# A change to a kernel

A Trainium2 kernel in raw Bass. Each change is traced through the code before it is run; then its result is given, and at the end why.

## The inputs

From the reference program:

~~~python
D_MODEL = 1024
BATCH = 1
SEQ = 256
DEPTH = 2
HEAD_DIM = 64
ROPE_THETA = 10000.0
EPS = 1e-6
SWA_WIDTH = D_MODEL // 2
SWA_Q_HEADS = SWA_WIDTH // HEAD_DIM
SWA_KV_HEADS = SWA_Q_HEADS // 4
SWA_GROUP = SWA_Q_HEADS // SWA_KV_HEADS
WINDOW = 128
BLOCK = 128
DIFF_V_DIM = 2 * HEAD_DIM
DIFF_WIDTH = D_MODEL - SWA_WIDTH
DIFF_HEADS = DIFF_WIDTH // DIFF_V_DIM
MIX_WIDTH = SWA_WIDTH + DIFF_WIDTH
COL_QA = SWA_Q_HEADS * HEAD_DIM
COL_KA = SWA_KV_HEADS * HEAD_DIM
COL_VA = SWA_KV_HEADS * HEAD_DIM
COL_QD = DIFF_HEADS * 2 * HEAD_DIM
COL_KD = DIFF_HEADS * 2 * HEAD_DIM
COL_VD = DIFF_HEADS * DIFF_V_DIM
IN_COLS = COL_QA + COL_KA + COL_VA + COL_QD + COL_KD + COL_VD
SPLITS = [COL_QA, COL_QA + COL_KA, COL_QA + COL_KA + COL_VA,
          COL_QA + COL_KA + COL_VA + COL_QD,
          COL_QA + COL_KA + COL_VA + COL_QD + COL_KD]
D_FF = 3584
N_EXPERTS = 8
TOP_K = 2
MOE_ROWS = 256
N_DENSE = (DEPTH + 1) // 2
N_MOE = DEPTH // 2
N_MOD = 6
def setup_inputs(seed: int = 0) -> dict:
    key = jax.random.key(seed)
    ks = jax.random.split(key, 24)
    f32 = jnp.float32
    nrm = lambda k, shape, s: jax.random.normal(k, shape, f32) * s
    D, F, E = D_MODEL, D_FF, N_EXPERTS
    return {
        "x": nrm(ks[0], (BATCH, SEQ, D), 1.0),
        "c": nrm(ks[1], (BATCH, D), 1.0),
        "positions": jnp.broadcast_to(jnp.arange(SEQ, dtype=jnp.int32)[None, :], (BATCH, SEQ)),
        "ada_w": nrm(ks[2], (DEPTH, D, N_MOD * D), D ** -0.5),
        "ada_b": nrm(ks[3], (DEPTH, N_MOD * D), 0.02),
        "norm_mix_g": 1.0 + nrm(ks[4], (DEPTH, D), 0.02),
        "norm_ffn_g": 1.0 + nrm(ks[5], (DEPTH, D), 0.02),
        "w_in": nrm(ks[6], (DEPTH, D, IN_COLS), D ** -0.5),
        "w_out": nrm(ks[7], (DEPTH, MIX_WIDTH, D), MIX_WIDTH ** -0.5),
        "sink": nrm(ks[8], (DEPTH, SWA_Q_HEADS), 0.5),
        "lam_q1": nrm(ks[9], (DEPTH, HEAD_DIM), 0.1),
        "lam_k1": nrm(ks[10], (DEPTH, HEAD_DIM), 0.1),
        "lam_q2": nrm(ks[11], (DEPTH, HEAD_DIM), 0.1),
        "lam_k2": nrm(ks[12], (DEPTH, HEAD_DIM), 0.1),
        "subln_g": 1.0 + nrm(ks[13], (DEPTH, DIFF_V_DIM), 0.02),
        "ffn_w_gate": nrm(ks[14], (N_DENSE, D, F), D ** -0.5),
        "ffn_w_up": nrm(ks[15], (N_DENSE, D, F), D ** -0.5),
        "ffn_w_down": nrm(ks[16], (N_DENSE, F, D), F ** -0.5),
        "router_w": nrm(ks[17], (N_MOE, D, E), D ** -0.5),
        "moe_w_gate": nrm(ks[18], (N_MOE, E, D, F), D ** -0.5),
        "moe_w_up": nrm(ks[19], (N_MOE, E, D, F), D ** -0.5),
        "moe_w_down": nrm(ks[20], (N_MOE, E, F, D), F ** -0.5),
        "final_g": 1.0 + nrm(ks[21], (D,), 0.02),
    }
def setup_inputs(seed=0):
    import zlib
    import numpy as np
    out = dict(_drawn_inputs(seed))
    spreads = {}
    factors = {'norm_mix_g': 2.72,
     'sink': 64.0,
     'lam_q1': 4.274,
     'lam_q2': 2.974,
     'subln_g': 3.343,
     'final_g': 7.581}
    for name, (base, spread) in spreads.items():
        noise = np.random.default_rng([zlib.crc32(name.encode()), seed]).standard_normal(out[name].shape)
        drawn = base * np.exp(spread * noise) if base else spread * noise
        out[name] = __import__('jax').numpy.asarray(drawn.astype(out[name].dtype))
    for name, factor in factors.items():
        out[name] = (out[name] * factor).astype(out[name].dtype)
    return out
~~~

## The kernel

This version passes the check below. Parts that the changes do not touch are left out, as marked.

~~~python
import collections
import math
from contextlib import ExitStack
import numpy as np
import concourse.bass as bass
from concourse import mybir
ALU = mybir.AluOpType
ACT = mybir.ActivationFunctionType
AX_X = mybir.AxisListType.X
F32 = mybir.dt.float32
F32R = mybir.dt.float32r
I32 = mybir.dt.int32
U32 = mybir.dt.uint32
P = 128
D = 1024
SEQ = 256
DEPTH = 2
NT = SEQ // P
KD = D // P
HEAD = 64
# ... lines 21 to 30 left out
N_EXP = 8
# ... lines 32 to 55 left out
IN_ORDER = [(0, 0), (1, 0), (0, 1), (1, 1)] + [(c, t) for c in range(2, IN_CHUNKS) for t in range(NT)]
IN_BANK = [0, 1, 2, 3, 4, 5, 6, 7, 0, 1]
OUT_ORDER = [(0, 0), (1, 0), (0, 1), (1, 1)]
OUT_BANK = {(0, 0): 2, (1, 0): 4, (0, 1): 3, (1, 1): 5}
# ... lines 60 to 65 left out
NPH = 4
WIDE = (1024, 1024, 1024, 512)
HU = 256
GU_CHUNKS = (4, 4, 4, 2)
DOWN_CHUNKS = (2, 2, 2, 1)
RAWS = 9
# ... lines 72 to 79 stand in the diff
SLOT_BASE = [sum(SLOT_CAP[:s]) for s in range(N_EXP)]
# ... lines 81 to 104 stand in the diff
    for g, chunk in enumerate(chunk_order()):
        if g == ROWS_FROM:
            queue.remove(ROWS_BUF)
# ... lines 108 to 110 left out
        plan[chunk] = (g, b, loads[b], before[b])
        before[b] = g
    return plan, before[ROWS_BUF]
CHUNK_PLAN, ROWS_FREE = plan_chunks()
N_CHUNKS = len(CHUNK_PLAN)
OVER_ORDER = ([("gu", 0, i) for i in range(4)] + [("gu", 1, i) for i in range(4)] + [("down", 0, i) for i in range(2)]
              + [("gu", 2, i) for i in range(4)] + [("down", 1, i) for i in range(2)]
              + [("gu", 3, i) for i in range(2)] + [("down", 2, i) for i in range(2)] + [("down", 3, 0)])
OVER_CHUNKS = len(OVER_ORDER)
OVER_RING = 8
STORED = [16 * sum(STORES[c] for passes in SLOT_PASSES[:s] for c in passes) for s in range(N_EXP)]
LAST_BANK = (0, 2, 3, 4)
# ... lines 123 to 125 left out
def pair(i):
    return (i + 4) % 8
Signals = collections.namedtuple(
# ... lines 129 to 135 stand in the diff
        return 32 * CHUNK_PLAN[(chunk[0], self.s, *chunk[1:])][2]
    def used(self, *chunk):
# ... lines 138 to 144 stand in the diff
        p = OVER_ORDER.index(chunk)
        per = len(range(p % OVER_RING, OVER_CHUNKS, OVER_RING))
        return self.s * (32 * per) + 32 * (p // OVER_RING + 1)
    def used(self, *chunk):
        return self.s * OVER_CHUNKS + (OVER_ORDER.index(chunk) + 1)
# ... lines 150 to 169 left out
        for slot in SPARE:
            holder[slot] = ("parts", IN_BASE[layer] + IN_PARTS)
        one, two = (last + 1) % RING, (last + 2) % RING
        for slot, (of, n) in zip((one, two) + SPARE + (one, two, last, one), ADA_LATER[layer]):
# ... lines 174 to 184 left out
    for (of, n), slot in zip(ADA_DENSE, ADA_DENSE_SLOT):
# ... lines 186 to 189 left out
def build(nc, x_in, c_in, positions, inv_freq, ada_w, ada_b, mix_g, ffn_g, w_in, w_out, sink,
# ... lines 191 to 193 left out
    with ExitStack() as ctx:
# ... lines 195 to 199 left out
        def place(name, shape, dtype, at=None):
            words = int(np.prod(shape[1:]))
            size = words * 4
            return nc.alloc_sbuf_tensor_at(name, shape, dtype, offset=region(size) if at is None else at)
# ... lines 204 to 207 left out
        at = region(2 * CH * 4)
# ... lines 209 to 211 left out
        spare = {slot: raw[r] for slot, r in zip(SPARE, (3, 5))}
        yg = place("y_rows", [P, 2, NT, D], F32, at_raw + ROWS_BUF * CH * 4)
        qk = place("qk", [P, NT, QK_TILES * P], F32, at)
        qkT = place("qkT", [P, QK_TILES, SEQ], F32, at + NT * QK_TILES * P * 4)
        x = place("x", [P, NT, D], F32)
        xn = place("xn", [P, NT, D], F32)
# ... lines 218 to 225 stand in the diff
        m_sgX = place("m_sgX", [P, HU], F32, at + 2048)
        m_actX = place("m_actX", [P, HU], F32, at + 3072)
        maTX = place("m_actTX", [P, 2, P], F32, at + 4096)
        ysbX = place("ysbX", [P, HU], F32, at + 5120)
# ... lines 230 to 232 left out
        at = at_work = region(17 * 1024)
# ... lines 234 to 249 left out
        aTl = place("actT_lo", [P, 2, 2, P], F32R, at + 6144)
        m_sg = place("m_sg", [P, 4, HU], F32, at)
        m_act = place("m_act", [P, 4, HU], F32, at + 4 * HU * 4)
# ... lines 253 to 261 stand in the diff
        before = place("before", [P, P], F32)
        at_mask = region(NT * SEQ * 4)
        mask = place("mask", [P, NT, SEQ], F32, at_mask)
# ... lines 265 to 282 left out
        A = place("A", [P, DEPTH, 2, KD], F32)
# ... lines 284 to 310 left out
        dest_f = place("dest_f", [P, NT, 2], F32)
# ... lines 312 to 318 left out
        pickT = place("pickT", [P, NT, P], F32, at_mask)
# ... lines 320 to 325 left out
        count = over_gate("count", [P, N_EXP])
        key = over_gate("key", [P, N_EXP])
        above = over_gate("above", [P, N_EXP, N_EXP])
        order = over_gate("order", [P, N_EXP])
# ... lines 330 to 347 left out
        rel = over_gate("rel", [P, NT, 2])
# ... lines 349 to 355 left out
        ps = ctx.enter_context(nc.psum_tensor("ps", [P, 8, 512], F32))
# ... lines 357 to 361 left out
        bias_loaded, table_ready = sem("bias_loaded"), sem("table_ready")
# ... lines 363 to 386 left out
        y_last, y_got, y_early, half_sq = sem("y_last"), sem("y_got"), sem("y_early"), sem("half_sq")
# ... lines 388 to 390 left out
        main = signals("m_", m_loaded)
        over = signals("o_", [sem(f"o_loaded{i}") for i in range(OVER_RING)])
        pick_last, turned_pick, pick_copied, last_ps = (
            sem("pick_last"), sem("turned_pick"), sem("pick_copied"), sem("last_ps"))
# ... lines 395 to 427 left out
        def gu_view(t, n):
            return t[:].rearrange("p (k g n) -> p k g n", g=2, n=WIDE[n])
# ... lines 430 to 439 stand in the diff
        def turn_bank(i, one_bank):
            return ps[:, 6, (i % 2) * 2 * P:(i % 2) * 2 * P + 2 * P] if one_bank else ps[:, 6 + i % 2, 0:2 * P]
# ... lines 442 to 448 left out
        def copied(n, i):
# ... lines 450 to 480 left out
        def _(sp):
# ... lines 482 to 492 left out
            def load(name, dst, src):
                slot, holder, _ = plan[name]
                free(holder)
                sp.dma_start(dst, src).then_inc(w_loaded[slot], 16)
            def ada(chunks):
                for layer, n in chunks:
                    slot = plan[("ada", layer, n)][0]
# ... lines 500 to 513 left out
            def columns_in(layer):
                for c in range(IN_CHUNKS) if layer else range(2, IN_CHUNKS):
                    n = 512 if c < IN_CHUNKS - 1 else 256
                    slot = plan[("in", layer, c)][0]
                    load(("in", layer, c), W[:, slot, 0:KD * n].rearrange("p (k n) -> p k n", k=KD),
                         in_v[layer, :, :, 512 * c:512 * c + n])
            def columns_out(layer, c):
                slot = plan[("out", layer, c)][0]
# ... lines 522 to 573 left out
            def overflow():
                with sp.Fori(0, MAX_OVER) as o:
                    used = sp.value_load(table[0:1, 1, bass.ds(o, 1)], min_val=0, max_val=1)
                    with sp.If(used > 0):
                        e = sp.value_load(table[0:1, 0, bass.ds(o + N_EXP, 1)], min_val=0, max_val=N_EXP - 1)
                        z = OverSlot(o)
                        for p, (kind, n, i) in enumerate(OVER_ORDER):
                            if p < OVER_RING:
                                sp.wait_ge(main.used, ROWS_FROM)
                            else:
                                sp.wait_ge(over.used, z.used(*OVER_ORDER[p - OVER_RING]))
                            load_chunk(z, over, e, kind, n, i)
                        sp.wait_ge(over.used, z.used(*OVER_ORDER[-1]))
                        sp.wait_ge(over.stored, o * 80 + 64)
                        sp.dma_start(over_mark[0:1, :], inv_freq[0:1, 0:1]).then_inc(over.stored, 16)
# ... lines 589 to 690 left out
        def _(act):
# ... lines 692 to 697 left out
            def high(q, wslot, hslot, off, n, loaded, freed):
# ... lines 699 to 701 left out
                act.activation(halves(hslot)[0][:, off:off + n], W[:, wslot, off:off + n],
                               ACT.Copy).then_inc(hi_done, 1)
# ... lines 704 to 706 left out
            def square(n, i):
                done, first, step = ((x_loaded, 16 * NT, 0), (x_mixed, 2, 2), (x_ffn, 2, 2), (x_mixed, 6, 2))[n]
                t = tiles_of(n)[i]
                act.wait_ge(done, first + i * step)
                act.activation(xn[:, t, :], x[:, t, :], ACT.Square, accum_out=ssq[:, t:t + 1]).then_inc(sq_done, 1)
# ... lines 712 to 717 left out
            def turned_high(n, i):
# ... lines 719 to 721 left out
                else:
                    act.wait_ge(tr_copied, copied(n, i))
                    src = tmp_part(i)
                act.activation(token_part(hTh, i), src, ACT.Copy).then_inc(tr_hi, 1)
            def lead_turned_high(p):
                i = LEAD_UNITS[p]
                act.wait_ge(tr_copied, p + 1)
                act.activation(token_part(hTh, i), tmp_part(p), ACT.Copy).then_inc(tr_hi, 1)
            def lead_high(c, h):
                q, wslot, hslot, off, n, freed = list(straight_parts("in", 0, c))[h]
                act.wait_ge(half_loaded if h else w_loaded[2], 16 * c + 16)
                act.activation(halves(hslot)[0][:, off:off + n], W[:, wslot, off:off + n],
                               ACT.Copy).then_inc(hi_done, 1)
# ... lines 735 to 737 left out
            def attention(layer):
                for m in range(0, QK_TILES // 2, 2):
                    act.wait_ge(qkT_ps, 7 * layer + m + 1)
                    act.activation(qkT[:, 2 * m:2 * m + 2, :], ps[:, 2, :].rearrange("p (m n) -> p m n", m=2),
                                   ACT.Copy).then_inc(qkT_even, 1)
                for j in range(PAIRS + 2):
# ... lines 744 to 750 left out
                    if j >= 2:
                        for i in range(2 * j - 4, 2 * j - 2):
# ... lines 753 to 757 left out
                            act.activation(PT[:, par, 0:n, :], ps[:, 3, 0:n * P].rearrange("p (k n) -> p k n", k=n),
                                           ACT.Copy).then_inc(pt_done, 1)
# ... lines 760 to 775 left out
            def dense():
                base, nu = FF_BASE[0], 4
                part = lambda b, i: high_part(base, plan["dense"], b, i)
                def silu(b, i):
                    if i < nu - 1:
                        act.wait_ge(gu_ps, b * (nu - 1) + (i + 1))
                    else:
                        act.wait_ge(parts_used, b * PARTS + (base + 4))
                    act.activation(sg[:, i % 2, :], ps[:, 4 + i % 2, 0:HB], ACT.Silu).then_inc(silu_done, 1)
                def turned(b, i, one_bank):
                    act.wait_ge(at_ps, b * nu + (i + 1))
                    act.activation(aTh[:, i % 2, :, :], turn_bank(i, one_bank).rearrange("p (k n) -> p k n", k=2),
                                   ACT.Copy).then_inc(at_hi, 1)
# ... lines 789 to 826 left out
                n = SLOT_CAP[LAST]
                act.dma_start(y_rows[SLOT_BASE[LAST]:, :].rearrange("(s p) n -> p s n", p=n),
                              fing[0:n, :].unsqueeze(1).broadcast_to(
                                  [n, 1 + MAX_OVER * OVER_CAP // n, D])).then_inc(rows_filled, 16)
# ... lines 831 to 833 left out
                last()
            def silu(sig, z, n):
# ... lines 836 to 898 stand in the diff
                        store_rows(over, z, lambda r, n, cols: y_over[bass.ds(o, 1), r:r + n, cols].rearrange(
# ... lines 900 to 911 stand in the diff
            act.activation(cosF[:, :, 0, :], arg[:, 1], ACT.Sin).then_inc(sin_done, 1)
            act.activation(cosF[:, :, 1, :], arg[:, 1], ACT.Sin).then_inc(sin_done, 1)
# ... lines 914 to 944 left out
            act.activation(rwhl[:, :, 0, :], rw[:], ACT.Copy).then_inc(rw_hi, 1)
# ... lines 946 to 981 left out
        def _(dve):
            step = Count(dve_step)
            def then(instruction):
                dve.wait_ge(dve_step, step.mark(instruction))
# ... lines 986 to 1033 left out
            def columns():
                dve.wait_ge(vec_ps, 1)
                then(dve.tensor_copy(vcols[:], ps[:, 3, 0:VECS]))
                dve.tensor_copy(c_rep[:], vcols[:, 0:KD].unsqueeze(2).broadcast_to([P, KD, 32])).then_inc(vec_cols, 1)
            def mod_round(layer, r):
                dve.wait_ge(ada_used, ADA_CHUNKS * layer + 4 * r + 4)
                dve.wait_ge(bias_loaded, 192 if layer else 64)
                bank = 7 if (layer, r) == (1, 0) else 2
                dve.tensor_tensor(modrow[:, r, :], ps[:, bank, :], modrow[:, r, :], ALU.add).then_inc(mod_ready, 1)
            def lead_round(n):
                rows, block, cols = lead_block(n)
                s, a = LEAD[n]
                dve.wait_ge(ada_used, n + 1)
                dve.tensor_copy(block, rows).then_inc(mod_ready if n == 3 else lead_mod, 1)
# ... lines 1048 to 1124 left out
            def rope(layer, c, t):
# ... lines 1126 to 1135 left out
                bank = ps[:, IN_BANK[j], :]
# ... lines 1137 to 1162 left out
            def maxima(layer, j):
                u, par, q, m, t = PAIRS * layer + j, j % 2, j % 4, pair(2 * j), j // 4
                dve.wait_ge(s_ps, u + 1)
                rows = score_rows(par)
# ... lines 1167 to 1253 left out
            def dense():
                base, nu = FF_BASE[0], 4
                part = lambda b, i: low_part(base, b, i)
                def gated(b, i):
                    dve.wait_ge(silu_done, b * nu + (i + 1))
                    dve.tensor_tensor(act_sb[:, i % 2, :], sg[:, i % 2, :], ps[:, 4 + i % 2, HB:2 * HB],
                                      ALU.mult).then_inc(act_done, 1)
                def turned(b, i, one_bank):
# ... lines 1262 to 1314 left out
            def picks(pick_rel, n, between):
                for t in range(NT):
                    i = dve.tensor_scalar(pick[:, t, 0:n], iota_row[:, 0:n], pick_rel[:, t, 0:1], None, ALU.is_equal)
                between(i)
                for t in range(NT):
                    i = dve.scalar_tensor_tensor(out=pick[:, t, 0:n], in0=iota_row[:, 0:n],
# ... lines 1321 to 1367 stand in the diff
                        picks(over_rel, OVER_CAP, half_picked).then_inc(over.pick, 1)
                        dve.wait_ge(over.pick, o + 1)
                        dve.tensor_scalar(over_rel[:], over_rel[:], -float(OVER_CAP), None, ALU.add).then_inc(over_less, 1)
                        dve.wait_ge(over_less, o + 1)
                        for n in range(NPH):
                            gated(over, z, n)
                        dve.wait_ge(main.stored, STORED[LAST])
                        output_rows(over, z).then_inc(over.y, 1)
                        dve.wait_ge(over.stored, o * 80 + 80)
                        dve.memset(over_end[:], 0.0)
            def gates_of_rows():
                dve.wait_ge(gate_ff, 8 * 16 * DEPTH)
                for h in range(2):
                    rows = slice(HEAD * h, HEAD * h + HEAD)
                    dve.tensor_copy(gate2[rows, :], gate[rows, 1, 512 * h:512 * h + 512])
                for q in range(4):
                    rows = slice(32 * q, 32 * q + 32)
                    i = dve.tensor_copy(gateX[rows, :], gate[rows, 1, HU * q:HU * q + HU])
                then(i)
# ... lines 1387 to 1411 stand in the diff
                    for r in range(2):
                        then(dve.scalar_tensor_tensor(out=x[:, t, :], in0=yg[:, r, t, :], scalar=w_before[:, t, r:r + 1],
                                                      in1=x[:, t, :], op0=ALU.mult, op1=ALU.add))
            def last_slot():
                for i in range(2 * NT):
# ... lines 1417 to 1419 left out
                    dve.tensor_tensor(x[:, t, cols], x[:, t, cols], ps[:, LAST_BANK[i], :], ALU.add).then_inc(moe_done, 1)
# ... lines 1421 to 1454 left out
            def places():
# ... lines 1456 to 1465 left out
                i.then_inc(main.pick, 1)
            def shares():
                dve.wait_ge(gap_exp, 1)
                then(dve.tensor_scalar(den2[:], edl[:], 1.0, None, ALU.add))
                then(dve.reciprocal(w12[:, 0, :], den2[:]))
                then(dve.tensor_tensor(w12[:, 1, :], w12[:, 0, :], edl[:], ALU.mult))
            def rows_of_tokens():
# ... lines 1473 to 1511 left out
                dve.tensor_copy(dest[:], dest_f[:].rearrange("p t r -> p (t r)")).then_inc(dest_ready, 1)
            def expert_table():
# ... lines 1514 to 1527 left out
                dve.tensor_copy(table[:], tabf[:]).then_inc(table_ready, 1)
            def split_weights():
                then(dve.tensor_scalar(row_last[:], dest_f[:], -float(SLOT_BASE[LAST]), None, ALU.add))
                then(dve.tensor_scalar(in_last[:], row_last[:], -0.5, None, ALU.is_gt))
                then(dve.scalar_tensor_tensor(out=in_last[:], in0=row_last[:], scalar=SLOT_CAP[LAST] - 0.5,
                                              in1=in_last[:], op0=ALU.is_lt, op1=ALU.mult))
                then(dve.tensor_tensor(w_last[:], in_last[:], w12[:].rearrange("p r t -> p t r"), ALU.mult))
                then(dve.tensor_tensor(w_before[:], w12[:].rearrange("p r t -> p t r"), w_last[:], ALU.subtract))
                for r, to in enumerate((pickw, pickw2)):
                    for t in range(NT):
                        for h in range(2):
                            i = dve.tensor_scalar(to[:, t, HEAD * h:HEAD * h + HEAD], iota_row[:, 0:HEAD],
                                                  row_last[:, t, r:r + 1], w_last[:, t, r:r + 1],
                                                  ALU.is_equal, ALU.mult)
                then(i)
                dve.tensor_tensor(pickw[:], pickw[:], pickw2[:], ALU.add).then_inc(pick_last, 1)
# ... lines 1544 to 1657 left out
        def _(pe):
# ... lines 1659 to 1730 left out
            def project(kind, layer, c, t, ks=range(KD)):
# ... lines 1732 to 1735 left out
                bank = OUT_BANK[(c, t)] if kind == "out" else IN_BANK[IN_ORDER.index((c, t))]
# ... lines 1737 to 1752 left out
            def attention(layer):
# ... lines 1754 to 1765 left out
                def scores_of(j):
# ... lines 1767 to 1769 left out
                    for e in range(2):
                        m = pair(2 * j + e)
                        for h in range(2):
# ... lines 1773 to 1776 left out
                            rows = slice(HEAD * h, HEAD * h + HEAD)
# ... lines 1778 to 1790 left out
                def values(i):
# ... lines 1792 to 1795 left out
                    for h in range(2 if m < 4 else 1):
                        width = HEAD if m < 4 else P
                        col = (m // 2) * HEAD if m < 4 else P + (m - 4) * P
# ... lines 1799 to 1849 left out
            def down(i, ns, b, is_first, is_last=False):
# ... lines 1851 to 1937 left out
            def positions_of():
                pe.wait_ge(chosen_ready, 2)
                at = [slice(i * N_EXP, i * N_EXP + N_EXP) for i in range(3)]
                pe.matmul(ps[:, 5, at[0]], before[:], chosen[:, 0, :], start=True, stop=True)
                for i, first in ((1, ones), (2, ones)):
                    pe.matmul(ps[:, 5, at[i]], first[:], chosen[:, 0, :], start=True, stop=False)
# ... lines 1944 to 1955 stand in the diff
                per = CH // (2 * WIDE[n])
                parts = [(c, b) for b in range(2 if n < NPH - 1 else 1) for c in z.passes if c != "X"]
                parts += [("X", 0)] if "X" in z.passes else []
                for i in range(GU_CHUNKS[n]):
                    buffer = z.buffer("gu", n, i)
                    pe.wait_ge(sig.loaded[buffer], z.loaded("gu", n, i))
# ... lines 1962 to 1970 stand in the diff
                        w = WIDE[n] // 4 if c == "X" else HU
                        for kk in range(per):
                            k = per * i + kk
                            for q in range(4):
                                g, at32 = q // parts32, r + 32 * (q % parts32)
# ... lines 1976 to 1991 stand in the diff
                            m_act[:, 2 * (c == "B") + q // 2, (q % 2) * P:(q % 2) * P + P])
# ... lines 1993 to 2007 stand in the diff
                                stationary = maT[:, c == "B", 2 * i + j % 2, HEAD * (j // 2):HEAD * (j // 2) + HEAD]
                            elif n < NPH - 1:
                                stationary = maTX[:, q % 2, 32 * (q // 2):32 * (q // 2) + 32]
                            else:
# ... lines 2012 to 2054 stand in the diff
                        for n in range(1, NPH):
                            unit_sums(over, z, n)
                            down_sums(over, z, n - 1)
                            turn_units(over, z, n)
# ... lines 2059 to 2076 stand in the diff
            pe.transpose(ps[:, 3, 0:VECS], vecrows[:], ident[0:VECS, 0:VECS]).then_inc(vec_ps, 1)
            pe.wait_ge(vec_cols, 1)
            lead_chunk(0)
# ... lines 2080 to 2157 left out
~~~

## The check

Each version is built for the chip and then run in the instruction-level simulator with its race detector on. The run must end, and the outputs must be finite and agree with the reference within bounds. A version can fail by a data race, a semaphore race, a deadlock, NaN or inf, wrong values, a read of memory that it has not written, or a refusal by the build. The simulator fills memory that was never written with NaN and refuses most reads of bytes that still belong to an earlier tile. The race detector takes semaphore waits and drains, with what follows from them, as order. Queue order serves between TensorE's matmuls and transposes, except in the row-tile case below; on another engine it does not order a compute instruction's write after an earlier compute instruction's read, whatever the distance. It also counts as data races, when nothing orders them, two engines on one PSUM bank and 32-partition quadrant, reads included; two matmuls from different row tiles of one tiling mode into one bank and quadrant; and two Pool instructions in which different Q7 cores both read or both write the same 16 partitions, the cores being counted from each operand's start partition. A wait on an engine's compute instruction covers its earlier compute instructions. Most reads of SBUF or PSUM bytes last written under another tensor's name are refused, padding included.

## Change 1, to the kernel above

~~~diff
--- before.py
+++ after.py
@@ -72,8 +72,9 @@
 FIRST_USE = (0, 1, 3, 5, 2, 4, 6, 7, 8)
 ROWS_BUF = 8
 ROWS_FROM = 147
-SLOT_RANK = (0, 4, 5, 1, 6, 3, 2, 7)
-SLOT_PASSES = ("AX", "A", "A", "ABX", "A", "AX", "AB", "A")
+SLOT_RANK = (0, 1, 6, 3, 7, 2, 4, 5)
+SLOT_PASSES = ("A", "ABX", "X", "AX", "X", "AB", "A", "A")
+GROUPS = ((0,), (1, 2), (3, 4), (5, 6), (7,))
 OVER_PASSES = "AB"
 PASS_ROWS = {"A": 64, "B": 64, "X": 32}
 SLOT_CAP = [sum(PASS_ROWS[c] for c in passes) for passes in SLOT_PASSES]
@@ -81,24 +82,37 @@
 OVER_BASE = sum(SLOT_CAP)
 OVER_CAP = 128
 LAST = N_EXP - 1
-MOST = max(SLOT_CAP)
+GROUP_OF = [j for j, group in enumerate(GROUPS) for s in group]
+GROUP_CAP = [sum(SLOT_CAP[s] for s in group) for group in GROUPS]
+GROUP_BASE = [SLOT_BASE[group[0]] for group in GROUPS]
+MOST = max(GROUP_CAP)
+GROUP_AT = [0, max(GROUP_CAP[0::2])]
+ROWS_WIDE = GROUP_AT[1] + max(GROUP_CAP[1::2])
 UNIT_BANKS = {"A": (0, 1), "B": (2, 3), "X": (4,)}
-DOWN_BANK = {"A": 5, "B": 6, "X": 7}
 TURN_AT = {"A": 1, "B": 3, "X": 4}
 STORES = {"A": 2, "B": 2, "X": 4}
+DOWN_AT = ({"A": (5, 0)}, {"A": (5, 0), "B": (6, 0), "X": (7, 0)}, {"X": (7, HU)}, {"A": (5, 0), "X": (7, 0)},
+           {"X": (7, HU)}, {"A": (5, 0), "B": (6, 0)}, {"A": (7, 0)}, {"A": (5, 0)})
+SHARES_BANK = (2, 4)
+DOWN_FREE = (0, 1, 0, 3, 0, 4, 5, 6)
+OVER_DOWN_AT = {"A": (5, 0), "B": (6, 0)}
+GATHER_BANKS = ((2, 3, 6, 7), (0, 1, 2, 3), (0, 1, 2, 3), (4,))
+FIRST_GATHER = (2,)
+OVER_GATHER = (2, 3)
+STEPS = [(s, n) for group in GROUPS for n in range(NPH) for s in group]
 def pass_row(passes, c):
     return sum(PASS_ROWS[d] for d in passes[:passes.index(c)])
+def step_before(s, n):
+    p = STEPS.index((s, n))
+    return [STEPS[p - 1]] if p and (s, n) != (LAST, 0) else []
+def ended_by(s, n):
+    return step_before(s, n) + ([(s, n)] if n == NPH - 1 and s >= LAST - 1 else [])
 def chunk_order():
     order = []
-    for s in range(N_EXP):
-        for n in range(NPH):
-            order += [("gu", s, n, i) for i in range(GU_CHUNKS[n])]
-            if n:
-                order += [("down", s, n - 1, i) for i in range(DOWN_CHUNKS[n - 1])]
-            elif s not in (0, LAST):
-                order += [("down", s - 1, NPH - 1, 0)]
-        if s >= LAST - 1:
-            order += [("down", s, NPH - 1, 0)]
+    for s, n in STEPS:
+        order += [("gu", s, n, i) for i in range(GU_CHUNKS[n])]
+        for t, m in ended_by(s, n):
+            order += [("down", t, m, i) for i in range(DOWN_CHUNKS[m])]
     return order
 def plan_chunks():
     queue, loads, before, plan = list(FIRST_USE), [0] * RAWS, [None] * RAWS, {}
@@ -129,7 +143,11 @@
     "Signals", "loaded used silu act turned copied pick gathered rows y stored")
 class MainSlot:
     def __init__(self, s):
-        self.s, self.passes, self.rows_at = s, SLOT_PASSES[s], s % 2
+        j = GROUP_OF[s]
+        self.s, self.passes, self.rows_at = s, SLOT_PASSES[s], GROUP_AT[j % 2] + SLOT_BASE[s] - GROUP_BASE[j]
+        self.down_at, self.down_free, self.starts = DOWN_AT[s], DOWN_FREE[s], s not in SHARES_BANK
+    def at(self, n):
+        return STEPS.index((self.s, n)) + 1
     def buffer(self, *chunk):
         return CHUNK_PLAN[(chunk[0], self.s, *chunk[1:])][1]
     def loaded(self, *chunk):
@@ -138,7 +156,10 @@
         return CHUNK_PLAN[(chunk[0], self.s, *chunk[1:])][0] + 1
 class OverSlot:
     def __init__(self, s):
-        self.s, self.passes, self.rows_at = s, OVER_PASSES, 0
+        self.s, self.passes, self.rows_at = s, OVER_PASSES, GROUP_AT[1]
+        self.down_at, self.down_free, self.starts = OVER_DOWN_AT, 0, True
+    def at(self, n):
+        return self.s * NPH + (n + 1)
     def buffer(self, *chunk):
         return OVER_ORDER.index(chunk) % OVER_RING
     def loaded(self, *chunk):
@@ -218,8 +239,8 @@
         at = region(2 * KD * SEQ * 4)
         hTh = place("hT_hi", [P, KD, SEQ], F32R, at)
         hTl = place("hT_lo", [P, KD, SEQ], F32R, at + KD * SEQ * 4)
-        hX = place("hX", [P, 2, KD, MOST], F32, at)
-        ysb = place("ysb", [P, 3, 512], F32, at + 2 * KD * MOST * 4)
+        hX = place("hX", [P, KD, ROWS_WIDE], F32, at)
+        ysb = place("ysb", [P, 3, 512], F32, at + KD * ROWS_WIDE * 4)
         at = region(3 * 512 * 4)
         modrow = place("modrow", [P, 3, 512], F32, at)
         gate2 = place("gate2", [P, 512], F32, at)
@@ -253,9 +274,9 @@
         maT = place("m_actT", [P, 2, 4, P], F32, at + 8 * HU * 4)
         at_pick = at + 12 * HU * 4
         pick = place("pick", [P, NT, MOST], F32, at_pick)
-        pickw = place("pickw", [P, NT, P], F32, at_pick + 1280)
-        pickw2 = place("pickw2", [P, NT, P], F32, at_pick + 2304)
-        gateX = place("gateX", [P, HU], F32, at_pick + 3328)
+        pickw = place("pickw", [P, NT, P], F32, at_pick + NT * MOST * 4)
+        pickw2 = place("pickw2", [P, NT, P], F32, at_pick + NT * MOST * 4 + 1024)
+        gateX = place("gateX", [P, HU], F32, at_pick + NT * MOST * 4 + 2048)
         ident = place("ident", [P, P], F32)
         iota_row = place("iota_row", [P, MOST], F32)
         ones = place("ones", [P, P], F32)
@@ -430,10 +451,7 @@
         pair_banks = ps.rearrange("p (a b) n -> p a b n", b=2)
         def wide_passes(passes):
             return sum(c != "X" for c in passes)
-        def gather_banks(before):
-            return (2, 3, 6) if "B" not in before else (3,) if "X" in before else (4,)
-        def gathered_at(passes, banks, k):
-            n = sum(PASS_ROWS[c] for c in passes)
+        def gathered_at(n, banks, k):
             per = 512 // n
             return ps[:, banks[k // per], (k % per) * n:(k % per) * n + n]
         hg_ff = [t[:].rearrange("p c (k g n) -> p c k g n", k=4, g=2) for t in (Hg, Lg)]
@@ -836,63 +854,61 @@
                 a, b = wide_passes(z.passes), 2 if n < NPH - 1 else 1
                 act.wait_ge(sig.used, z.used("gu", n, GU_CHUNKS[n] - 1))
                 if "X" in z.passes:
-                    act.activation(m_sgX[:, 0:WIDE[n] // 4], ps[:, 4, 0:WIDE[n] // 4], ACT.Silu)
-                act.activation(m_sg.rearrange("p (a b) n -> p a b n", b=2)[:, 0:a, 0:b, :],
-                               pair_banks[:, 0:a, 0:b, 0:HU], ACT.Silu).then_inc(sig.silu, 1)
+                    i = act.activation(m_sgX[:, 0:WIDE[n] // 4], ps[:, 4, 0:WIDE[n] // 4], ACT.Silu)
+                if a:
+                    i = act.activation(m_sg.rearrange("p (a b) n -> p a b n", b=2)[:, 0:a, 0:b, :],
+                                       pair_banks[:, 0:a, 0:b, 0:HU], ACT.Silu)
+                i.then_inc(sig.silu, 1)
             def turned_units(sig, z, n):
                 j = 4 if n < NPH - 1 else 2
-                act.wait_ge(sig.turned, z.s * NPH + (n + 1))
+                act.wait_ge(sig.turned, z.at(n))
                 if "X" in z.passes:
-                    act.activation(maTX[:, 0:j // 2, :], ps[:, 4, 0:j * HEAD].rearrange("p (j n) -> p j n", n=P),
-                                   ACT.Copy)
+                    i = act.activation(maTX[:, 0:j // 2, :], ps[:, 4, 0:j * HEAD].rearrange("p (j n) -> p j n", n=P),
+                                       ACT.Copy)
                 for c in z.passes:
                     if c != "X":
                         i = act.activation(maT[:, c == "B", 0:j, :],
                                            ps[:, TURN_AT[c], 0:j * P].rearrange("p (j n) -> p j n", n=P), ACT.Copy)
                 i.then_inc(sig.copied, 1)
-            def modulated_rows(sig, z, banks):
-                n = sum(PASS_ROWS[c] for c in z.passes)
-                act.wait_ge(sig.gathered, z.s + 1)
+            def modulated_rows(sig, count, at, n, banks):
+                act.wait_ge(sig.gathered, count)
                 for k in range(KD):
-                    a = act.activation(hX[:, z.rows_at, k, 0:n], gathered_at(z.passes, banks, k), ACT.Identity,
+                    a = act.activation(hX[:, k, at:at + n], gathered_at(n, banks, k), ACT.Identity,
                                        bias=modc[:, 1, 3, k:k + 1], scale=A[:, 1, 1, k:k + 1])
                 a.then_inc(sig.rows, 1)
+            def modulated_group(j, banks):
+                modulated_rows(main, j + 1, GROUP_AT[j % 2], GROUP_CAP[j], banks)
             def store_rows(sig, z, to):
                 act.wait_ge(sig.y, z.s + 1)
                 for c in z.passes:
                     r = pass_row(z.passes, c)
                     for h in range(STORES[c]):
                         n, w = PASS_ROWS[c], D // STORES[c]
-                        src = ysbX[n * h:n * h + n, :] if c == "X" else ysb[n * h:n * h + n, DOWN_BANK[c] - 5, :]
+                        src = ysbX[n * h:n * h + n, :] if c == "X" else ysb[n * h:n * h + n, z.down_at[c][0] - 5, :]
                         act.dma_start(to(r, n, slice(w * h, w * h + w)), src).then_inc(sig.stored, 16)
             def store_main(s):
                 store_rows(main, MainSlot(s),
                            lambda r, n, cols: y_rows[SLOT_BASE[s] + r:SLOT_BASE[s] + r + n, cols])
-            def slot(s):
+            def step(s, n):
                 z = MainSlot(s)
-                silu(main, z, 0)
-                turned_units(main, z, 0)
-                if s not in (0, LAST):
-                    store_main(s - 1)
-                for n in (1, 2):
-                    silu(main, z, n)
-                    turned_units(main, z, n)
-                if s < LAST:
-                    modulated_rows(main, MainSlot(s + 1), gather_banks(z.passes))
-                else:
-                    act.wait_ge(turned_pick, 1)
-                    act.activation(pickT[:], ps[:, 2, 0:NT * P].rearrange("p (t n) -> p t n", t=NT),
-                                   ACT.Copy).then_inc(pick_copied, 1)
-                silu(main, z, 3)
-                turned_units(main, z, 3)
-                if s == LAST - 1:
-                    store_main(s)
+                if n == NPH - 1 and s == GROUPS[GROUP_OF[s]][-1]:
+                    if s < LAST:
+                        modulated_group(GROUP_OF[s] + 1, GATHER_BANKS[GROUP_OF[s]])
+                    else:
+                        act.wait_ge(turned_pick, 1)
+                        act.activation(pickT[:], ps[:, 2, 0:NT * P].rearrange("p (t n) -> p t n", t=NT),
+                                       ACT.Copy).then_inc(pick_copied, 1)
+                silu(main, z, n)
+                turned_units(main, z, n)
+                for t, m in ended_by(s, n):
+                    if m == NPH - 1 and t < LAST:
+                        store_main(t)
             def overflow():
                 with act.Fori(0, MAX_OVER) as o:
                     used = act.value_load(table[0:1, 1, bass.ds(o, 1)], min_val=0, max_val=1)
                     with act.If(used > 0):
                         z = OverSlot(o)
-                        modulated_rows(over, z, (2, 3))
+                        modulated_rows(over, o + 1, z.rows_at, OVER_CAP, OVER_GATHER)
                         for n in range(NPH):
                             silu(over, z, n)
                             turned_units(over, z, n)
@@ -900,12 +916,12 @@
                             "a p n -> p (a n)"))
             def experts():
                 act.wait_ge(gate_ff, 8 * 16 * DEPTH)
-                modulated_rows(main, MainSlot(0), (2, 3))
-                for s in range(LAST):
-                    slot(s)
-                act.wait_ge(table_ready, 1)
-                overflow()
-                slot(LAST)
+                modulated_group(0, FIRST_GATHER)
+                for s, n in STEPS:
+                    if (s, n) == (LAST, 0):
+                        act.wait_ge(table_ready, 1)
+                        overflow()
+                    step(s, n)
             square(0, 0)
             square(0, 1)
             act.wait_ge(arg_ready, 1)
@@ -1321,47 +1337,54 @@
                                                  scalar=pick_rel[:, t, 1:2], in1=pick[:, t, 0:n],
                                                  op0=ALU.is_equal, op1=ALU.add)
                 return i
-            def picks_of(s):
-                then(dve.tensor_scalar(rel[:], dest_f[:], -float(SLOT_BASE[s]), None, ALU.add))
-                dve.wait_ge(main.gathered, s)
-                picks(rel, SLOT_CAP[s], then).then_inc(main.pick, 1)
+            def picks_of(j):
+                then(dve.tensor_scalar(rel[:], dest_f[:], -float(GROUP_BASE[j]), None, ALU.add))
+                dve.wait_ge(main.gathered, j)
+                picks(rel, GROUP_CAP[j], then).then_inc(main.pick, 1)
             def gated(sig, z, n):
                 a, b = wide_passes(z.passes), 2 if n < NPH - 1 else 1
-                dve.wait_ge(sig.silu, z.s * NPH + (n + 1))
+                dve.wait_ge(sig.silu, z.at(n))
                 if "X" in z.passes:
                     w = WIDE[n] // 4
-                    dve.tensor_tensor(m_actX[:, 0:w], m_sgX[:, 0:w], ps[:, 4, w:2 * w], ALU.mult)
-                at = [m.rearrange("p (a b) n -> p a b n", b=2)[:, 0:a, 0:b, :] for m in (m_act, m_sg)]
-                dve.tensor_tensor(at[0], at[1], pair_banks[:, 0:a, 0:b, HU:2 * HU], ALU.mult).then_inc(sig.act, 1)
+                    i = dve.tensor_tensor(m_actX[:, 0:w], m_sgX[:, 0:w], ps[:, 4, w:2 * w], ALU.mult)
+                if a:
+                    at = [m.rearrange("p (a b) n -> p a b n", b=2)[:, 0:a, 0:b, :] for m in (m_act, m_sg)]
+                    i = dve.tensor_tensor(at[0], at[1], pair_banks[:, 0:a, 0:b, HU:2 * HU], ALU.mult)
+                i.then_inc(sig.act, 1)
             def output_rows(sig, z):
                 a = wide_passes(z.passes)
                 dve.wait_ge(sig.used, z.used("down", NPH - 1, 0))
                 if "X" in z.passes:
-                    dve.tensor_tensor(ysbX[:], ps[:, 7, 0:HU], gateX[:], ALU.mult)
-                return dve.tensor_tensor(ysb[:, 0:a, :], ps[:, 5:5 + a, :],
-                                         gate2[:].unsqueeze(1).broadcast_to([P, a, 512]), ALU.mult)
+                    bank, col = z.down_at["X"]
+                    i = dve.tensor_tensor(ysbX[:], ps[:, bank, col:col + HU], gateX[:], ALU.mult)
+                if a:
+                    bank = z.down_at["A"][0]
+                    i = dve.tensor_tensor(ysb[:, bank - 5:bank - 5 + a, :], ps[:, bank:bank + a, :],
+                                          gate2[:].unsqueeze(1).broadcast_to([P, a, 512]), ALU.mult)
+                return i
             def output_main(s):
                 if s:
                     dve.wait_ge(main.stored, STORED[s])
                 output_rows(main, MainSlot(s)).then_inc(main.y, 1)
-            def slot(s):
-                z = MainSlot(s)
-                gated(main, z, 0)
-                if s not in (0, LAST):
-                    output_main(s - 1)
-                if s < LAST:
-                    picks_of(s + 1)
-                gated(main, z, 1)
-                gated(main, z, 2)
-                gated(main, z, 3)
-                if s == LAST - 1:
-                    output_main(s)
+            def step_of(s, n):
+                gated(main, MainSlot(s), n)
+                for t, m in ended_by(s, n):
+                    if m == NPH - 1 and t < LAST:
+                        output_main(t)
+                j = GROUP_OF[s]
+                if (s, n) == (GROUPS[j][0], 0) and j < len(GROUPS) - 1:
+                    picks_of(j + 1)
+                if (s, n) == (0, 0):
+                    gates_of_rows()
+                if (s, n) == (0, 1):
+                    shares()
+                    split_weights()
             def overflow():
                 with dve.Fori(0, MAX_OVER) as o:
                     used = dve.value_load(table[0:1, 1, bass.ds(o, 1)], min_val=0, max_val=1)
                     with dve.If(used > 0):
                         z = OverSlot(o)
-                        dve.wait_ge(main.gathered, N_EXP)
+                        dve.wait_ge(main.gathered, len(GROUPS))
                         def half_picked(i):
                             i.then_inc(over_picked, 1)
                             dve.wait_ge(over_picked, o + 1)
@@ -1387,25 +1410,14 @@
             def experts():
                 rows_of_tokens()
                 expert_table()
-                gated_first()
-                for s in range(1, LAST):
-                    slot(s)
-                dve.wait_ge(table_ready, 1)
-                overflow()
-                slot(LAST)
+                for s, n in STEPS:
+                    if (s, n) == (LAST, 0):
+                        dve.wait_ge(table_ready, 1)
+                        overflow()
+                    step_of(s, n)
                 earlier_slots()
                 dve.wait_ge(main.used, MainSlot(LAST).used("down", NPH - 1, 0))
-                dve.tensor_tensor(ysb[:, 2, :], ps[:, 5, :], gate2[:], ALU.mult).then_inc(y_last, 1)
-            def gated_first():
-                z = MainSlot(0)
-                gated(main, z, 0)
-                picks_of(1)
-                gates_of_rows()
-                gated(main, z, 1)
-                shares()
-                split_weights()
-                gated(main, z, 2)
-                gated(main, z, 3)
+                dve.tensor_tensor(ysb[:, 0, :], ps[:, 5, :], gate2[:], ALU.mult).then_inc(y_last, 1)
             def earlier_slots():
                 dve.wait_ge(y_got, 16 * 2 * NT)
                 for t in range(NT):
@@ -1944,12 +1956,11 @@
                     mm = pe.matmul(ps[:, 5, at[i]], (before if i == 1 else ones)[:], chosen[:, 1, :],
                                    start=False, stop=True)
                 mm.then_inc(pos_ps, 1)
-            def gather(sig, z, banks):
-                n = sum(PASS_ROWS[c] for c in z.passes)
-                pe.wait_ge(sig.pick, z.s + 1)
+            def gather(sig, count, n, banks):
+                pe.wait_ge(sig.pick, count)
                 for k in range(KD):
                     for t in range(NT):
-                        mm = pe.matmul(gathered_at(z.passes, banks, k), xn[:, t, k * P:k * P + P], pick[:, t, 0:n],
+                        mm = pe.matmul(gathered_at(n, banks, k), xn[:, t, k * P:k * P + P], pick[:, t, 0:n],
                                        start=(t == 0), stop=(t == NT - 1))
                 mm.then_inc(sig.gathered, 1)
             def unit_sums(sig, z, n, between=None):
@@ -1962,9 +1973,9 @@
                     weights = gu_view(raw[buffer], n)
                     waited = i > 0 or (n == 0 and (sig is over or z.s == 0))
                     for c, b in parts:
-                        bank, r = UNIT_BANKS[c][b], pass_row(z.passes, c)
+                        bank, r = UNIT_BANKS[c][b], z.rows_at + pass_row(z.passes, c)
                         if not waited and bank in TURN_AT.values():
-                            pe.wait_ge(sig.copied, z.s * NPH + n)
+                            pe.wait_ge(sig.copied, z.at(n) - 1)
                             waited = True
                         rows = PASS_ROWS[c]
                         groups, parts32 = P // rows, rows // 32
@@ -1976,16 +1987,14 @@
                                 at = w * (groups * b + g)
                                 mm = pe.matmul(
                                     ps[32 * q:32 * q + 32, bank, 0:2 * w].rearrange("p (g n) -> p g n", g=2),
-                                    hX[:, z.rows_at, k, at32:at32 + 32], weights[:, kk, :, at:at + w],
+                                    hX[:, k, at32:at32 + 32], weights[:, kk, :, at:at + w],
                                     start=(k == 0), stop=(k == KD - 1), skip_group_check=True)
                     mm.then_inc(sig.used, 1)
                     if i == 0 and between is not None:
                         between()
             def turn_units(sig, z, n):
-                pe.wait_ge(sig.act, z.s * NPH + (n + 1))
+                pe.wait_ge(sig.act, z.at(n))
                 j = 4 if n < NPH - 1 else 2
-                if n == NPH - 1 and sig is main and z.s < LAST and TURN_AT["B"] in gather_banks(z.passes):
-                    pe.wait_ge(sig.rows, z.s + 2)
                 for c in z.passes:
                     for q in range(j // 2 if c == "X" else j):
                         src = m_actX[:, q * P:q * P + P] if c == "X" else (
@@ -1993,15 +2002,18 @@
                         mm = pe.transpose(ps[:, TURN_AT[c], q * P:q * P + P], src, ident[:])
                 mm.then_inc(sig.turned, 1)
             def down_sums(sig, z, n):
-                pe.wait_ge(sig.copied, z.s * NPH + (n + 1))
-                if n == 0 and sig is main and z.s:
-                    pe.wait_ge(sig.y, z.s)
+                pe.wait_ge(sig.copied, z.at(n))
+                if n == 0 and z.down_free:
+                    pe.wait_ge(main.y, z.down_free)
+                if n == NPH - 1 and not z.starts:
+                    pe.wait_ge(main.y, z.s)
                 for i in range(DOWN_CHUNKS[n]):
                     buffer = z.buffer("down", n, i)
                     pe.wait_ge(sig.loaded[buffer], z.loaded("down", n, i))
                     for c in z.passes:
                         rows = PASS_ROWS[c]
                         w = rows * D // P
+                        bank, col = z.down_at[c]
                         for j in range(4):
                             q = 4 * i + j
                             if c != "X":
@@ -2012,43 +2024,38 @@
                                 stationary = maTX[:, 0, 32 * q:32 * q + 32]
                             for quarter in range(4):
                                 g, half = quarter // (rows // 32), quarter % (rows // 32)
-                                mm = pe.matmul(ps[32 * quarter:32 * quarter + 32, DOWN_BANK[c], 0:w],
+                                mm = pe.matmul(ps[32 * quarter:32 * quarter + 32, bank, col:col + w],
                                                stationary[:, 32 * half:32 * half + 32],
                                                raw[buffer][:, D * j + w * g:D * j + w * g + w],
-                                               start=(n == 0 and q == 0), stop=(n == NPH - 1 and j == 3),
+                                               start=(n == 0 and q == 0 and z.starts), stop=(n == NPH - 1 and j == 3),
                                                skip_group_check=True)
                     mm.then_inc(sig.used, 1)
-            def slot(s):
-                z = MainSlot(s)
+            def step(s, n):
+                z, j = MainSlot(s), GROUP_OF[s]
                 def next_rows():
-                    banks = gather_banks(z.passes)
-                    if TURN_AT["B"] in banks and "B" in z.passes:
-                        pe.wait_ge(main.copied, z.s * NPH + 3)
-                    gather(main, MainSlot(s + 1), banks)
+                    gather(main, j + 2, GROUP_CAP[j + 1], GATHER_BANKS[j])
                 def last_picks():
                     pe.wait_ge(pick_last, 1)
                     for t in range(NT):
                         mm = pe.transpose(ps[:, 2, t * P:t * P + P], pickw[:, t, :], ident[:])
                     mm.then_inc(turned_pick, 1)
-                pe.wait_ge(main.rows, s + 1)
-                unit_sums(main, z, 0)
-                if s not in (0, LAST):
-                    down_sums(main, MainSlot(s - 1), NPH - 1)
-                turn_units(main, z, 0)
-                for n in range(1, NPH):
-                    unit_sums(main, z, n, (next_rows if s < LAST else last_picks) if n == NPH - 1 else None)
-                    down_sums(main, z, n - 1)
-                    turn_units(main, z, n)
-                if s >= LAST - 1:
-                    down_sums(main, z, NPH - 1)
+                if (s, n) == (GROUPS[j][0], 0):
+                    pe.wait_ge(main.rows, j + 1)
+                ends = n == NPH - 1 and s == GROUPS[j][-1]
+                unit_sums(main, z, n, (next_rows if s < LAST else last_picks) if ends else None)
+                for t, m in step_before(s, n):
+                    down_sums(main, MainSlot(t), m)
+                turn_units(main, z, n)
+                if n == NPH - 1 and s >= LAST - 1:
+                    down_sums(main, z, n)
             def overflow():
                 with pe.Fori(0, MAX_OVER) as o:
                     used = pe.value_load(table[0:1, 1, bass.ds(o, 1)], min_val=0, max_val=1)
                     with pe.If(used > 0):
                         z = OverSlot(o)
                         pe.wait_ge(main.y, LAST)
-                        pe.wait_ge(main.rows, N_EXP)
-                        gather(over, z, (2, 3))
+                        pe.wait_ge(main.rows, len(GROUPS))
+                        gather(over, o + 1, OVER_CAP, OVER_GATHER)
                         pe.wait_ge(over.rows, o + 1)
                         unit_sums(over, z, 0)
                         turn_units(over, z, 0)
@@ -2059,18 +2066,18 @@
                         down_sums(over, z, NPH - 1)
                         pe.wait_ge(over.y, o + 1)
             def experts():
-                gather(main, MainSlot(0), (2, 3))
-                for s in range(LAST):
-                    slot(s)
-                pe.wait_ge(table_ready, 1)
-                overflow()
-                slot(LAST)
+                gather(main, 1, GROUP_CAP[0], FIRST_GATHER)
+                for s, n in STEPS:
+                    if (s, n) == (LAST, 0):
+                        pe.wait_ge(table_ready, 1)
+                        overflow()
+                    step(s, n)
                 pe.wait_ge(pick_copied, 1)
                 pe.wait_ge(y_last, 1)
                 for i in range(4):
                     t, h = tiles_of(2 * DEPTH)[i // 2], i % 2
                     rows = slice(HEAD * h, HEAD * h + HEAD)
-                    pe.matmul(ps[:, LAST_BANK[i], :], pickT[rows, t, :], ysb[rows, 2, :],
+                    pe.matmul(ps[:, LAST_BANK[i], :], pickT[rows, t, :], ysb[rows, 0, :],
                               start=True, stop=True).then_inc(last_ps, 1)
             pe.wait_ge(setup_done, SETUP)
             pe.wait_ge(vec_silu, 1)
~~~

### Trace

**Step 1. The hunks in order.**
- Constants: new `SLOT_RANK`, `SLOT_PASSES`, `GROUPS`, `GROUP_AT`, `DOWN_AT`, `DOWN_FREE`, `GATHER_BANKS`, `STEPS`; chunk order by step.
- `MainSlot`/`OverSlot`: `rows_at`, `down_at`, `down_free`, `starts`, `at(n)`.
- `hX` flat with `ROWS_WIDE` columns; `ysb` offset; `pick`, `iota_row` widened; `pickw`, `pickw2`, `gateX` moved.
- ACT: `i` carries the increment, one `modulated_group` per group, stores by `ended_by`.
- DVE: picks per group, outputs by `ended_by`, final product in `ysb[:, 0, :]`.
- PE: gather per group, `turn_units` loses a `rows` wait, `down_sums` gets two `main.y` waits, down columns from `down_at`.

**Step 2. Sizes.** Caps are 64,160,32,96,32,128,64,64, which sum to 640. Group caps are 64,192,128,192,64, so `MOST`=192, `GROUP_AT`=[0,128], `ROWS_WIDE`=320. `hX` takes 8·320·4=10240 B, as 2·8·160·4 did. `ysb` adds 6144, giving 16384 = `2 * KD * SEQ * 4`. `gateX` ends at 12288+1536+2048+1024=16896 of 17408. `iota_row` grows 128 B; its filling is in lines left out, as is the SBUF total.

**Step 3. Chunk counts.** `STEPS` runs (0,0..3), (1,0),(2,0),(1,1),(2,1)…, (5,3),(6,3), (7,0..3). `ended_by(6,3)` is [(5,3),(6,3)] and `step_before(7,0)` is []. Seven slots give 7·21=147 chunks before (7,0), equal to `ROWS_FROM`. PE issues units of the step, down of the step before, then its own down at (6,3) and (7,3): the same order as `chunk_order`. The SP loop over chunks is left out.

**Step 4. Is `hX` overwritten while read?** Group 1 sits at 128..320, group 2 at 0..128, group 3 at 128..320, group 4 at 0..64, overflow at 128..256. Group 2's write waits `main.gathered` 3, raised by PE in (2,3) after group 0's matmuls; the remaining reads of (2,3) are at 288..320. Group 4's rows survive overflow. PE reads `z.rows_at + pass_row`: slot 2 at 128+160=288, matching its offset from `GROUP_BASE`. Disjoint or ordered in each case.

**Step 5. Gather capacity.** n=64: 8 per bank, one bank. n=192: 2 per bank, four banks, 384 columns. n=128: 4 per bank, so only banks 0 and 1 of the list. All k values fit.

**Step 6. Gather banks against turns and sums.**
- In (0,3) banks 2,3,6,7 are written while slot 0 uses 0, 1 and 5. (1,0) waits `main.rows` 2.
- In (2,3) banks 0,1 are written. Bank 1 held the turn of (1,3). Chunk 0 of X touches bank 4, so `pe.wait_ge(sig.copied, z.at(n) - 1)` covers (1,3) before the gather. Bank 0 was released by the `sig.act` wait in `turn_units` of (1,3).
- In (4,3) banks 0..3: the same wait, for (3,3).
- In (6,3) bank 4: last turned at (4,3) and long copied.

The removed wait on `sig.rows` protected bank 3 from turns. The group-ending slots are A, X, X, A, turning to bank 1 or 4; the matching gathers use 2/3/6/7, 0/1, 0..3 and 4. The pairs are (1 vs 2,3,6,7), (4 vs 0,1), (4 vs 0..3), (1 vs 4): no overlap.

**Step 7. Unit banks without a wait.** At (6,3) the only part is bank 0, so chunk 0 never waits `copied`. Does the turn of (6,3) overwrite bank 1 too early? `down_sums` of (5,3) comes between and waits `copied` of (5,3). Bank 0's readers finished before `sig.act` of (5,3), already awaited. At (7,0) no down comes between the units and the turn, but bank 1 triggers `copied` ≥ 28.

**Step 8. Sharing bank 7.** Slot 1 X uses columns 0..255 with start; slot 2 X uses 256..511 without. The Trainium skill's PSUM page says a first_mm clears bits for the whole 2 KiB bank in the written quadrants, and a later matmul overwrites where the bit is clear. `down(1,0)` runs at (2,0), `down(2,0)` at (1,1), so the four quadrants are cleared first and slot 2 overwrites, then adds. No later start hits bank 7 until slot 3. Slots 3 and 4 repeat this: `down(3,0)` at (4,0), `down(4,0)` at (3,1).

**Step 9. PE writes against DVE reads of banks 5..7.** `main.y` is s+1 after output s.
- Output 1 reads 5,6,7 after `down(1,3)`, issued in (2,3). `down(2,2)` came earlier. `down(2,3)` in (3,0) waits y ≥ 2.
- Output 2 reads bank 7; `down(3,0)` waits y ≥ 3.
- Output 3: `down(4,3)` waits y ≥ 4, and so does `down(5,0)` for banks 5,6.
- Output 4: `down(6,0)`, with start on bank 7, waits y ≥ 5.
- Output 5 reads 5,6 while PE writes only 7 for slot 6; `down(7,0)` waits y ≥ 6.
- Output 0: `down(1,0)` waits y ≥ 1.

Every next writer has its count.

**Step 10. Can those waits form a cycle?** At (3,0) PE waits y 2 before turning. DVE gives output 1 at (2,3), needing `down(1,3)` and `stored` for slot 0, stored by ACT at (1,0). Output 2 needs slot 1's stores, issued by ACT after `turned_units` (2,3). At (6,3) DVE output 6 waits slot 5's stores; ACT issues them after the turn of (6,3), which needs only `gated`, run before the outputs. No cycle.

**Step 11. SBUF hand-overs.** `maT`/`maTX` are written after `turned` of p, which PE issues after `down(p-1)`. `m_act` for p follows silu p, after ACT saw `turned` p-1. `pick` is rewritten after `gathered` ≥ j, and PE takes it at count j+1. Slot 6 writes and stores `ysb` index 7−5=2. The last product writes index 0: its previous store, slot 5's, is covered by output 6's `STORED[6]` wait; overflow's by `over.stored` ≥ o·80+80. The final matmul reads index 0 after `y_last`.

**Step 12. X-only slots.** `a`=0 skips the wide instructions; `i` is bound by the X branch in silu, copy, gated and output. `mm` is bound in turn and down. For over, `at(n) - 1` gives the old `s*NPH + n`. PE's `main.rows` and DVE's `main.gathered` overflow waits are 5, which group 4 supplies before (7,0).

**Step 13. Weighing.** No fault was found. The riskiest access is slot 2's and 4's unstarted sum into bank 7 beside slots 1 and 3; the order of `down(1,0)` before `down(2,0)` and `pe.wait_ge(main.y, z.s)` close it. What remains open are left-out lines: the SP loop, the rank table, the `iota_row` fill and the SBUF total. The forecast is that the version passes.

Verdict before the run: it passes the check (chance of passing: 82 in 100).

### Result

The version passed the check.

## Why change 1 passed

A near version failed with a data race:

~~~text
PsumBankConflict: PSUM bank conflict (core 0): PE WRITE(ps) and the earlier DVE READ(ps) both use PSUM bank 7, partitions 0-31, and nothing orders them: the earlier instruction is DVE instruction #680 and engine PE is only synchronized with DVE instructions through #679.
Prior Instruction I-4069 : DVE TensorTensor wait:S[m_used]>=62 out=[dt.float32@ysbX_77_set:[[256, 128], [1, 256]]] in=[dt.float32@ps_set+3584:[[4096, 128], [1, 256]], dt.float32@gateX_103_set:[[256, 128], [1, 256]]] op=AluOpType.mult 
[cut]
~~~

From that version to this one:

~~~diff
--- before.py
+++ after.py
@@ -95,5 +95,5 @@
            {"X": (7, HU)}, {"A": (5, 0), "B": (6, 0)}, {"A": (7, 0)}, {"A": (5, 0)})
 SHARES_BANK = (2, 4)
-DOWN_FREE = (0, 1, 0, 2, 3, 4, 5, 6)
+DOWN_FREE = (0, 1, 0, 3, 0, 4, 5, 6)
 OVER_DOWN_AT = {"A": (5, 0), "B": (6, 0)}
 GATHER_BANKS = ((2, 3, 6, 7), (0, 1, 2, 3), (0, 1, 2, 3), (4,))
@@ -2006,4 +2006,6 @@
                 if n == 0 and z.down_free:
                     pe.wait_ge(main.y, z.down_free)
+                if n == NPH - 1 and not z.starts:
+                    pe.wait_ge(main.y, z.s)
                 for i in range(DOWN_CHUNKS[n]):
                     buffer = z.buffer("down", n, i)
~~~

The easiest break is bank 7, where slots 1 and 2, and slots 3 and 4, hold output sums at once. `output_main(1)` reads columns 0..255 while `down_sums` of (2,3), issued in step (3,0), writes columns 256..511 of the same bank and quadrants. Disjoint columns do not help: the PSUM page and the message both count collisions per bank and 32-partition quadrant.

`if n == NPH - 1 and not z.starts: pe.wait_ge(main.y, z.s)` waits for y 2 before that write, and for y 4 before (4,3).

The near version lacked it. Its message names a DVE read into `ysbX` at `ps_set+3584`, bank 7 column 0, with `m_used`>=62. Counting chunks, 62 is `down(1,3)`, so the reader is output 1. The PE write is not named; it is likely `down(2,3)`, the first bank 7 write after it. The near table's `DOWN_FREE[3]` = 2 acted only at `down(3,0)`, one step later.

`DOWN_FREE[3]` = 3 also orders the starting `down(3,0)` after output 2's read of bank 7; with 2 that pair was unordered (not run). `DOWN_FREE[4]` = 0 is enough, since `down(4,0)` follows `down(3,0)` on PE and no output read of bank 7 comes between.

On a chip. No chip run of this version is shown, and a pass in the simulator leaves that open.

The trace in hindsight. The forecast was right. Step 9 decided it: it paired each output's read with the next PE writer, including "`down(2,3)` in (3,0) waits y ≥ 2", the very wait the near version lacked. Step 8 correctly settled the shared accumulation bits in bank 7. Recounts agree: `ROWS_WIDE` 320, `gateX` end 16896 of 17408, 147 chunks before (7,0), `copied` 28 there. Step 2 left the `iota_row` fill and SBUF total open, step 3 the SP loop, step 13 also the rank table; the pass settles these for the checker.

To carry over. When two outputs come to share a PSUM bank in different columns, pair every read of one with every write of the other by bank and quadrant, including the last accumulation of the slot that does not start the bank, not only its first.
